# A change to a kernel

A Trainium2 kernel in raw Bass. Each change is traced through the code before it is run; then its result is given, and at the end why.

## The inputs

From the reference program:

~~~python
D_MODEL = 1024
BATCH = 1
SEQ = 512
DEPTH = 2
GRID_W = 64
CTX_LEN = 256
N_EVEN = (DEPTH + 1) // 2
N_ODD = DEPTH // 2
MLA_HEADS = 8
MLA_Q_RANK = 384
MLA_KV_RANK = 256
MLA_NOPE = 64
MLA_ROPE = 32
MLA_V = 64
MLA_QK = MLA_NOPE + MLA_ROPE
GQA_HEADS = 8
GQA_KV_HEADS = 2
GQA_DIM = 64
EVEN_SPLITS = (MLA_Q_RANK, MLA_KV_RANK, MLA_ROPE, GQA_HEADS * GQA_DIM,
               GQA_KV_HEADS * GQA_DIM, GQA_KV_HEADS * GQA_DIM)
EVEN_IN = sum(EVEN_SPLITS)
EVEN_MIX = MLA_HEADS * MLA_V + GQA_HEADS * GQA_DIM
MLSTM_HEADS = 8
MLSTM_QK = 64
MLSTM_V = 128
MLSTM_CONV = 3
MLSTM_CHUNK = 64
ODD_SPLITS = (2 * MLSTM_HEADS * MLSTM_QK, MLSTM_HEADS * MLSTM_V, MLSTM_HEADS * MLSTM_V, 4 * MLSTM_HEADS)
ODD_IN = sum(ODD_SPLITS)
D_FF = 2816
FFN_CONV = 3
Q_BLOCK = 128
ROPE_THETA = 10000.0
EPS = 1e-6
HEAD_DIM = 64
ATTN_HEADS = 8
KV_HEADS = 2
Q_PER_KV = ATTN_HEADS // KV_HEADS
ATTN_WIDTH = ATTN_HEADS * HEAD_DIM
KV_WIDTH = KV_HEADS * HEAD_DIM
WINDOW = 128
BLOCK = 128
def setup_inputs(seed=0):
    out = dict(first_inputs(seed))
    for name, value in second_inputs(seed + 1).items():
        if name != "x":
            out[name + "_2"] = value
    return out
def setup_inputs(seed=0):
    import zlib
    import numpy as np
    out = dict(_drawn_inputs(seed))
    spreads = {}
    factors = {'norm1_g': 4.199,
     'norm2_g': 2.668,
     'ffn_conv_b': 8.0,
     'mla_qa_g': 8.0,
     'mla_w_qb': 2.957,
     'mla_kva_g': 8.0,
     'mla_q_g': 8.0,
     'mla_k_g': 8.0,
     'gqa_q_g': 8.0,
     'gqa_k_g': 8.0,
     'ml_conv_b': 40.434,
     'ml_out_g': 6.998,
     'b_mod_2': 3.332,
     'g_post_2': 8.046,
     'sink_2': 24.367,
     'conv_b_2': 8.0}
    for name, (base, spread) in spreads.items():
        noise = np.random.default_rng([zlib.crc32(name.encode()), seed]).standard_normal(out[name].shape)
        drawn = base * np.exp(spread * noise) if base else spread * noise
        out[name] = __import__('jax').numpy.asarray(drawn.astype(out[name].dtype))
    for name, factor in factors.items():
        out[name] = (out[name] * factor).astype(out[name].dtype)
    return out
~~~

## The kernel

This version passes the check below. Parts that the changes do not touch are left out, as marked.

~~~python
from contextlib import ExitStack
import numpy as np
import concourse.bass as bass
from concourse import mybir
F32 = mybir.dt.float32
F32R = mybir.dt.float32r
ALU = mybir.AluOpType
AF = mybir.ActivationFunctionType
AX = mybir.AxisListType.X
P = 128
D = 1024
KD = D // P
CTX, LAT = 256, 512
TOK = CTX + LAT
# ... lines 15 to 26 left out
for _name, _w in (
    ("c", 4 * KD), ("norm1", 2 * KD), ("norm2", 2 * KD), ("ada_b", 2 * 48), ("mod_b", 2 * 24),
    ("ffn_w", 2 * 3 * FT), ("ffn_b", 2 * FT), ("qa_g", 3), ("kva_g", 2), ("mq_g", 1), ("mk_g", 1),
# ... lines 30 to 35 left out
NPARAM = _n
class Job:
    def __init__(self, kind, src, layer, k, cols, row=0, **more):
        self.kind, self.src, self.layer, self.k, self.cols, self.row = kind, src, layer, k, cols, row
# ... lines 40 to 47 left out
def ada_jobs(src, layer, blk, a, b):
    return [Job("ada", src, layer, 4, [((2 * c + q // 2) * 2 * P, 2 * P)], row=q % 2 * 4 * P, blk=blk, group=c, q=q)
            for c in range(a // 4, b // 4) for q in range(4)]
def mixed(main, extra, per=1, every=1):
    out, extra = [], list(extra)
    for i, j in enumerate(main):
        out.append(j)
# ... lines 55 to 58 left out
def ffn_jobs(layer, t0):
    out = []
    for g, (a, b) in enumerate(GROUPS):
        for i in range(a, b):
            out.append(Job("gate", "ffn_w_up", layer, KD, [(i * P, P)], t0=t0, i=i, g=g, at=i - a))
            out.append(Job("val", "ffn_w_up", layer, KD, [(FF + i * P, P)], t0=t0, i=i, g=g, at=i - a))
        for m in range(KD):
            out.append(Job("addx", "ffn_w_down", layer, b - a, [(m * P, P)], row=a * P, t0=t0, col=m,
                           blk=layer, gate=40, rhs="hid", step=("down", layer, g, m)))
    return out
def plan():
    ph = []
    ph.append(("cvec",))
    ph.append(stream(ada_jobs("ada_w", 0, 0, 0, 16)))
    ph.append(("norm", dict(id="a1", t0=0, g="norm1", gl=0, blk=0, shift=0, scale=8)))
    even = [Job("krope", "att_w_in", 0, KD, [(None, 64), (640, 32)])]
# ... lines 75 to 80 stand in the diff
    even += [Job("qk", "att_w_in", 0, KD, [(base + 512, P)], dst="GK", at=0, g="gk_g", norm="BLK64", dim=64,
# ... lines 82 to 88 stand in the diff
    even += [Job("tokmaj", "mla_w_kvb", 0, 2, [(2 * i * P + 64, 64), ((2 * i + 1) * P + 64, 64)], dst="VM",
                 at=i, width=512, rhs="hid", lo=3) for i in range(4)]
    ph.append(stream(mixed(even, ada_jobs("ada_w", 0, 0, 28, 48), 1)))
    ph.append(("attn", "even"))
    rows = [(0, 512)] + [(512 + h * 64, 64) for j in range(4) for h in (j, j + 4)]
    ph.append(stream([Job("addx", "att_w_out", 0, KD, [(m * P, P)], rows=rows, col=m, blk=0, gate=16, rhs="h",
                          step=("attout", m)) for m in range(KD)]))
    ph.append(("norm", dict(id="a2", t0=0, g="norm2", gl=0, blk=0, shift=24, scale=32)))
    ph.append(stream(mixed(ffn_jobs(0, 0), ada_jobs("ada_w", 1, 1, 0, 48), 2, 2)))
    ph.append(("norm", dict(id="b1", t0=0, g="norm1", gl=1, blk=1, shift=0, scale=8)))
# ... lines 99 to 104 left out
    ph.append(stream(odd))
    ph.append(("mlstm",))
    ph.append(stream([Job("addx", "ml_w_out", 0, KD, [(m * P, P)], col=m, blk=1, gate=16, rhs="hl", t0=CTX,
                          step=("mlout", m)) for m in range(KD)]))
    ph.append(("norm", dict(id="b2", t0=CTX, g="norm2", gl=1, blk=1, shift=24, scale=32)))
    ph.append(("reload",))
    ph.append(stream(mixed(ffn_jobs(1, CTX), ada_jobs("w_mod_2", 0, 2, 0, 24) + ada_jobs("w_mod_2", 1, 3, 0, 24), 2, 2)))
    for l in range(2):
        t0 = 0 if l == 0 else CTX
        ph.append(("norm", dict(id=f"s{l}", t0=0, g="pre_g", gl=l, blk=2 + l, shift=0, scale=8)))
        s = [Job("qk", "w_in_2", l, KD, [(j * 64, 64), ((j + 4) * 64, 64)], dst="SQT", at=j, scale=0.125, rope="G",
                 t0=t0) for j in range(4)]
        s += [Job("qk", "w_in_2", l, KD, [(512, P)], dst="SK", at=0, scale=1.0, rope="G")]
# ... lines 118 to 125 left out
        ph.append(stream(s))
        ph.append(("attn", f"win{l}"))
        ph.append(("fourier", l))
        ph.append(("merge", l))
        rows = [(h * 64, 64) for j in range(4) for h in (j, j + 4)] + [(768, 256), (512, 256)]
        ph.append(stream([Job("yout", "w_out_2", l, KD, [(m * P, P)], rows=rows, col=m, rhs="h", t0=t0)
                          for m in range(KD)]))
        ph.append(("post", l))
# ... lines 134 to 172 left out
def numbered():
    ph = plan()
# ... lines 175 to 187 left out
    return ph, [j for p in ph if p[0] == "jobs" for j in p[1]]
# ... lines 189 to 200 left out
class Engine:
# ... lines 202 to 205 left out
    def wait_ge(self, sem, value):
        if value > self.seen.get(id(sem), 0):
            self.eng.wait_ge(sem, value)
            self.seen[id(sem)] = value
    def own(self):
        return self.steps.sems[self.name], self.count
    def mark(self, *key):
        self.count += 1
        self.also(*key)
        return self.steps.sems[self.name], 1
    def also(self, *key):
        if key:
            self.steps.at[key] = (self.name, self.count)
def build_program(nc, dram, step):
# ... lines 220 to 223 left out
    def sb(name, shape, off, dt=F32):
        return nc.alloc_sbuf_tensor_at(name, shape, dt, offset=base + int(off * kb))
# ... lines 226 to 233 left out
    T = [sb(f"T{i}", [P, TOK], 173 + 3 * i)[:, :] for i in range(6)]
    TR = sb("TR", [P, 4, LAT], 191)
    rope = {"G": (TR[:, 0, :], TR[:, 1, :]), "M": (TR[0:96, 2, :], TR[0:96, 3, :])}
    CONST = sb("CONST", [P, 7, P], 199)
    IDENT, ONES, BLK64, ROTG, ROTM, GE, LE = (CONST[:, i, :] for i in range(7))
# ... lines 239 to 242 left out
    STAT = sb("STAT", [P, 64], rest + 0.0625)
# ... lines 244 to 247 left out
    EPSC = STAT[:, 60:61]
# ... lines 249 to 253 left out
    CQ = sb("CQ", [P, 3, TOK], 140)
    CKV = sb("CKV", [P, 2, TOK], 149)
    VM = sb("VM", [P, 6, 512], 140)
    GQ = sb("GQ", [P, 4, TOK], 155)
    GK = sb("GK", [P, 1, TOK], 167)
    VG = sb("VG", [P, 6, P], 170)
    MQ = sb("MQ", [96, HEADS, TOK], 24)
    MK = sb("MK", [96, HEADS, TOK], 48)
# ... lines 262 to 268 stand in the diff
    HX = sb("HX", [P, KD, LAT], 40)
    QA = sb("QA", [P, 4, 2, LAT], 56)
    LQ = sb("LQ", [P, 4, LAT], 104)
    LK = sb("LK", [P, 4, TOK], 112)
    MV = sb("MV", [P, 6, HEADS, P + 1], 124)
    OS = sb("OS", [P, KD, LAT], 148.25)
# ... lines 275 to 295 left out
    ring_of = dict(CQ=CQ, CKV=CKV, GQ=GQ, GK=GK, VG=VG, MQ=MQ, VM=VM, SQT=SQT, SK=SK, SV=SV, GA=GA,
                   UF=UF, SGF=SGF, CV=CV)
    pairs = [ctx.enter_context(nc.psum_tensor(f"pair{i}", [P, D], F32)) for i in range(3)]
    side = [ctx.enter_context(nc.psum_tensor(f"side{i}", [P, LAT], F32)) for i in range(2)]
    def sem(name):
        return ctx.enter_context(nc.semaphore(name))
    step.sems = {n: sem(n) for n in ("pe_done", "act_done", "dve_done", "pool_done")}
# ... lines 303 to 310 left out
    for j in jobs:
        offs.append(o)
        o += P * j.k * j.m
    def par(name, i=0, p=P):
        c = PARAMS[name] + i
        return PAR[0:p, c:c + 1]
# ... lines 317 to 327 left out
    def attn_pairs(which):
# ... lines 329 to 347 left out
        else:
            l = int(which[3])
            t0 = 0 if l == 0 else CTX
            for qt in range(t0 // P, 6):
# ... lines 352 to 356 left out
                if own:
                    first = [1 if i < qt else 2 for i in beside]
# ... lines 359 to 370 left out
    def attn_half(x, half):
        first = x["nt"] - x["nt"] // 2
# ... lines 373 to 380 left out
    def ln_exp(act, dst, src, dim, key):
        n = dst.shape[0]
        act.wait_ge(*act.own())
        nc.scalar.activation(dst, src, AF.Ln, bias=EPSC[0:n, :], scale=1.0 / dim).then_inc(*act.mark(*(key + ("ln",))))
        act.wait_ge(*act.own())
        nc.scalar.activation(dst, dst, AF.Exp, scale=-0.5).then_inc(*act.mark(*(key)))
# ... lines 387 to 402 left out
    def state_psum(d, t):
        n = 4 * d + t
        bank = (pairs[2][:, 0:LAT], pairs[2][:, LAT:D], side[1][:, :])[n // 3]
# ... lines 406 to 436 left out
    def mlstm_pe(pe, mm, take, free):
        for bank in (0, 1, 2, "side0", "side1"):
# ... lines 439 to 458 left out
        def falls(i, d):
            if (i, d) != (0, 0):
                pe.wait_ge(*step("qa", i - (d == 0), 1 - d))
            spread(side[0], i, d, AROW[:, 0:LAT]).then_inc(*pe.mark("ma", i, d))
# ... lines 463 to 490 left out
        def negmax(h):
            for d in range(2):
                bank = pairs[2][:, d * LAT:d * LAT + LAT]
# ... lines 494 to 500 left out
                mm(bank, MBAND[:, 0, :], MBAND[:, 1 + d, :].unsqueeze(1).to_broadcast([P, 4, P]), start=False, stop=True).then_inc(*pe.mark("mnm", h, d))
# ... lines 502 to 547 left out
        free[0] = free[1] = [("mixed", n), ("weighed", n - 1, 1)]
        free[2] = [("decay", n, d) for d in range(2)]
# ... lines 550 to 554 left out
    def gate_rows_act(act, A):
# ... lines 556 to 558 left out
        A(W[:, 0:CTX], G[:, 0:CTX], AF.Exp, bias=STAT[:, 8:9]).then_inc(*act.mark())
        for j in range(4):
            c = CTX + j * P
            A(W[:, c:c + P], G[:, c:c + P], AF.Exp, bias=STAT[:, 4 + j:5 + j]).then_inc(*act.mark())
        act.also("wrows")
        for j in range(4):
            A(AROW[:, j * P:j * P + P], nM[:, CTX + j * P:CTX + j * P + P], AF.Exp, bias=STAT[:, 12 + j:13 + j]).then_inc(*act.mark())
        A(AROW[:, LAT:LAT + 4], STAT[:, 16:20], AF.Exp).then_inc(*act.mark("arows"))
        A(T[0][:, CTX:TOK], T[0][:, CTX:TOK], AF.Exp).then_inc(*act.mark("nerows"))
    def mlstm_act(act, A):
        for i in range(4):
            for d in range(2):
                act.wait_ge(*step("mst", i, d))
                A(CST[:, i, state_from(d)[0], d, :], state_psum(d, 0), AF.Copy, scale=1.0).then_inc(*act.mark("state0", i, d))
            act.also("state0", i)
        def decays(h):
            for d in range(2):
# ... lines 576 to 579 left out
                for j in range(4):
                    A(decay_tile(h, d, j), pairs[2][:, d * LAT + j * P:d * LAT + j * P + P], AF.Exp, bias=GC[:, j, c:c + 1]).then_inc(*act.mark())
                act.also("decay", h, d)
        def rms(h):
            m = STAT[:, 32 * (h % 2) + 16:32 * (h % 2) + 20]
            for j in range(4):
                act.wait_ge(*step("mixed", h, j))
                A(LH[:, h, j * P:j * P + P], HX[:, h, j * P:j * P + P], AF.Square, accum_out=m[:, j:j + 1]).then_inc(*act.mark())
            act.wait_ge(*act.own())
            A(m, m, AF.Ln, bias=EPSC, scale=1.0 / P).then_inc(*act.mark())
            act.wait_ge(*act.own())
            A(m, m, AF.Exp, scale=-0.5).then_inc(*act.mark("hrstd", h))
# ... lines 592 to 604 left out
    def gate_rows_dve(dve, V, part):
        TT, STT, TS = V.tensor_tensor, V.scalar_tensor_tensor, V.tensor_scalar
# ... lines 607 to 609 left out
        if part == 1:
# ... lines 611 to 613 left out
            STT(F, nM, 0.0, T[5], ALU.min, ALU.subtract).then_inc(*dve.mark())
# ... lines 615 to 660 left out
    def mlstm_dve(dve, V):
        TT, STT, TS = V.tensor_tensor, V.scalar_tensor_tensor, V.tensor_scalar
        dve.wait_ge(*step("rb"))
        V.tensor_copy(RB, side[1][:, 0:32]).then_inc(*dve.mark("rbread"))
# ... lines 665 to 672 left out
        def queries(i, d):
            dve.wait_ge(*step("ma", i, d))
            TT(QA[:, i, d, :], LQ[:, i, :], side[0][:, :], ALU.mult).then_inc(*dve.mark("qa", i, d))
        def chain(i):
            dve.wait_ge(*step("rbread"))
            for n in range(3):
                for d in range(2):
# ... lines 680 to 686 left out
                    STT(CST[:, i, to, d, :], CST[:, i, j, d, :], RB[:, c:c + 1], state_psum(d, 1 + n), ALU.mult, ALU.add).then_inc(*dve.mark("link", i, d, n))
# ... lines 688 to 698 left out
        def weigh(h):
            for d in range(2):
                dve.wait_ge(*step("ms", h))
                dve.wait_ge(*step("decay", h, d))
                STT(decay(h, d), score_psum(h).rearrange("p (c x) -> p c x", c=2), 0.125, decay(h, d), ALU.mult, ALU.mult).then_inc(*dve.mark("weighed", h, d))
        def mix(h):
# ... lines 705 to 712 left out
            STT(STAT[:, st:st + 8], STAT[:, st:st + 8], -1.0, STAT[:, st:st + 8], ALU.mult, ALU.max).then_inc(*dve.mark())
# ... lines 714 to 722 left out
            for j in range(4):
                hx = HX[:, h, j * P:j * P + P]
                dve.wait_ge(*step("back", h, j))
                STT(hx, out_psum(0, j)[:, 0:P], rec[:, j:j + 1], hx, ALU.mult, ALU.add).then_inc(*dve.mark("mixed", h, j))
            dve.also("mixed", h)
        def scale(h):
# ... lines 729 to 733 left out
            dve.also("hscaled", h)
        def gate(h):
            dve.wait_ge(*step("mt", h))
            STT(OS[:, h, :], side[1][:, :], par("out_g", h), OS[:, h, :], ALU.mult, ALU.mult).then_inc(*dve.mark("hmul", h))
        def low(h):
# ... lines 739 to 743 left out
        for h in range(HEADS):
# ... lines 745 to 749 left out
            scale(h)
            if h:
                low(h - 1)
        gate(HEADS - 1)
        low(HEADS - 1)
    @block.tensor
    def _(eng):
        pe = Engine(eng, "pe_done", step)
# ... lines 758 to 764 stand in the diff
        def job(j, tokens=None, last=True):
            s = j.n % NRING
            wh, wl = ([t[:, s, k * j.m:(k + 1) * j.m] for k in range(j.k)] for t in (WH, WL))
            if j.kind == "ada":
                half, round = j.more["q"] // 2, j.more["q"] % 2
                if j.more["q"] == 0:
                    pe.wait_ge(*step("cvec", 0 if j.src == "ada_w" else 1))
                    take("side1")
                pe.wait_ge(w_loaded[s], 16 * (j.n // NRING + 1))
                for k in range(j.k):
                    strip = side[1][32 * k:32 * k + 32, half * 2 * P:half * 2 * P + 2 * P]
                    ins = mm(strip, CVP[:, round * 4 + k, :], RAW[:, s, k * j.m:(k + 1) * j.m],
                             start=round == 0, stop=round == 1, tile_position=(0, 32 * k))
                free["side1"] = [("arow", j.more["blk"], j.more["group"])]
                ins.then_inc(*pe.mark("mm", j.n))
                return
            if j.pair is None:
                j.pair = uses[0] % 2
                uses[0] += 1
                take(j.pair)
# ... lines 785 to 787 left out
            src = j.more.get("rhs", "h")
            lo = j.more.get("lo", 0)
            if src == "hid":
                rh, rl = DH, DL
            elif src == "hl":
# ... lines 793 to 795 left out
            off = 0 if src == "hl" or (src == "hid" and j.t0) else j.t0
            n = TOK - j.t0
            for c, e in tokens or [(c, min(n, c + 512)) for c in range(0, n, 512)]:
                for k in range(j.k):
                    pe_wait_rhs(j, src, k + lo, j.t0 + c, j.t0 + e)
# ... lines 801 to 804 left out
            if last:
                ins.then_inc(*pe.mark("mm", j.n))
                free[pr] = [("psum_read", j.n)]
        def pe_wait_rhs(j, src, k, a, b):
            if src == "hid" and j.kind == "addx":
                pe.wait_ge(*step("hid", j.layer, j.more["step"][2], k))
            elif src == "hid":
                pe.wait_ge(*step("low", k))
            else:
                for key in state["hready"]:
# ... lines 815 to 818 left out
        def sums(sq, ones, n, rows, key, wait):
            take(2)
# ... lines 821 to 824 left out
            ins.then_inc(*pe.mark(*key))
        def sums_of(s, first, last, key):
            mm(sum_psum(s), ONES, first, start=True, stop=False)
            mm(sum_psum(s), ONES, last, start=False, stop=True).then_inc(*pe.mark(*key))
        def sums_of_columns(s, a, b):
            for k in range(KD):
# ... lines 831 to 836 stand in the diff
            elif p[0] == "jobs":
                js = p[1]
                for j in js:
                    j.pair = None
                held = [j for j in js if j.kind != "ada"][0:2]
                normed = state["first"] and not any(j.t0 for j in held)
                state["first"] = False
                for stage, j in staged(js):
                    if stage == 0 and normed and j is held[0]:
                        job(j, [(512, TOK), (CTX, 512)], last=False)
                    elif stage == 0 and normed and j is held[1]:
                        job(j, [(512, TOK), (CTX, 512)], last=False)
                        for x in held:
                            job(x, [(0, CTX)])
                    elif stage == 0:
                        if state["columns"] and j not in held:
# ... lines 853 to 858 stand in the diff
                        if j.kind == "ada":
                            key = j.more["blk"], j.more["group"]
                            take(2)
                            pe.wait_ge(*step("arow", *key))
                            for f in range(4):
                                ins = mm(pairs[2][:, 2 * f:2 * f + 2], AR[key[0] > 0][:, f * P:f * P + P], par2("sel"), start=True, stop=True)
                            ins.then_inc(*pe.mark("acol", *key))
                            free[2] = [("mod",) + (key[0], 4 * key[1])]
                        if j.kind == "qk" and "norm" in j.more:
                            sums(T[j.alt], BLK64 if j.more["norm"] == "BLK64" else ONES, TOK, j.m, ("ss", j.n), ("sq", j.n))
                            free[2] = [("rstd", j.n, "ln")]
                        if j.kind == "tokmaj":
                            take(2)
# ... lines 872 to 875 left out
                            free[2] = [("vdone", j.n)]
                        if j.kind == "kh":
                            sums(T[j.alt], ONES, TOK, 96, ("ss", j.n), ("sq", j.n))
                            free[2] = [("rstd", j.n, "ln")]
                    if stage == 2:
                        if (j.kind == "qk") or j.kind == "krope":
                            take("side0")
# ... lines 883 to 886 left out
                            ins = mm(side[0][0:j.m, :], rot[0:j.m, 0:j.m], b[:, lat0:lat0 + LAT], start=True, stop=True)
                            ins.then_inc(*pe.mark("rot", j.n))
                            free["side0"] = [("rotread", j.n)]
            elif p[0] == "norm":
                q = p[1]
                take(2)
                if q["id"] == "s1":
                    sums_of_columns(0, CTX, TOK)
                    state["columns"] = True
                else:
                    pe.wait_ge(*step("nacc", q["id"], KD - 2))
                    for s, a, b in lat_first(q["t0"]):
                        pe.wait_ge(*step("nsq", q["id"], s, KD - 1))
                        sums_of(s, T[2][:, a:b], T[1][:, a:b], ("nss", q["id"], s))
                free[2] = [("nrstd", q["id"], s, "ln") for s, a, b in lat_first(q["t0"])]
# ... lines 902 to 916 stand in the diff
                pe.wait_ge(*step("ready", w))
                pe.wait_ge(*step("ready_act", w))
                for bank in (0, 1, 2, "side0", "side1"):
                    take(bank)
                if w != "even":
                    pe.wait_ge(*step("sinks"))
                    pe.wait_ge(*step("band", w))
                def scores(p):
                    x = prs[p]
                    pieces = []
                    for c0, n, k in x["k"]:
                        for a, b in ((c0, min(512, c0 + n)), (max(512, c0), c0 + n)):
                            if a < b:
                                whole = b - a == n
                                pieces.append((a, b, k if whole else [t[:, a - c0:b - c0] for t in k]))
# ... lines 932 to 941 left out
                    if x["split"]:
# ... lines 943 to 949 left out
                        for n, (a, b, k) in enumerate(pieces):
                            for s in range(2):
                                piece(s, a, b, k, n == 0 and x["mask"] is not None)
                                if x["wide"] > 512:
                                    first_bank(s, b)
                                    if x["L"] == 512:
                                        pe.also("s", w, p, s)
# ... lines 957 to 1068 left out
    def _(eng):
        act = Engine(eng, "act_done", step)
        A = nc.scalar.activation
# ... lines 1072 to 1083 left out
        def epilogue(j, pr):
            n = TOK - j.t0
            ps = pairs[pr][:, 0:n]
            m = j.more
            if j.kind == "ada":
                key = m["blk"], m["group"]
                if m["q"] == 3:
# ... lines 1091 to 1094 left out
                    A(AR[key[0] > 0], side[1][:, :], AF.Copy, scale=1.0).then_inc(*act.mark("arow", *key))
            elif j.kind == "keep":
                act.wait_ge(*step("mm", j.n))
                act.wait_ge(*act.own())
                A(ring_of[m["dst"]][:, m["at"], 0:n], ps, AF.Identity).then_inc(*act.mark("psum_read", j.n))
            elif j.kind == "silu":
                act.wait_ge(*step("mm", j.n))
                act.wait_ge(*act.own())
                A(ring_of[m["dst"]][:, m["at"], 0:n], ps, AF.Silu).then_inc(*act.mark("psum_read", j.n))
            elif j.kind == "krope":
                act.wait_ge(*step("mm", j.n))
                act.wait_ge(*act.own())
                A(T[4][0:96, :], pairs[pr][0:96, 0:TOK], AF.Square).then_inc(*act.mark("krsq"))
                act.wait_ge(*act.own())
                A(KR[0:96, :], pairs[pr][0:96, 0:TOK], AF.Copy, scale=1.0).then_inc(*act.mark("psum_read", j.n))
            elif j.kind == "tokmaj":
# ... lines 1111 to 1113 left out
                A(vrow(j), pairs[pr][:, 0:TOK], AF.Copy, scale=1.0).then_inc(*act.mark("vrow", j.n))
# ... lines 1115 to 1117 left out
            elif j.kind == "qk":
                act.wait_ge(*step("mm", j.n))
                if "norm" in m:
# ... lines 1121 to 1123 left out
                    A(T[j.alt][0:j.m, :], pairs[pr][0:j.m, 0:TOK], AF.Square).then_inc(*act.mark("sq", j.n))
                else:
                    act.wait_ge(*act.own())
                    A(ring_of[m["dst"]][:, m["at"], 0:n], ps, AF.Copy, scale=m["scale"]).then_inc(*act.mark("psum_read", j.n))
                    act.also("scaled", j.n)
            elif j.kind == "kh":
                act.wait_ge(*step("mm", j.n))
                act.wait_ge(*step("krsqcopy" if m["at"] < 2 else "sqfree", j.n))
                A(T[j.alt][0:64, :], pairs[pr][0:64, 0:TOK], AF.Square).then_inc(*act.mark("sq", j.n))
            elif j.kind == "gate":
# ... lines 1134 to 1138 left out
                A(T[i % 2][:, 0:n], ps, AF.Identity, scale=par("ffn_w", (j.layer * 3 + 1) * FT + i), bias=par("ffn_b", j.layer * FT + i)).then_inc(*act.mark("cmid", j.n))
# ... lines 1140 to 1146 left out
            elif j.kind == "mlqk":
# ... lines 1148 to 1152 left out
                A(T[i % 2][:, 0:n], ps, AF.Identity, scale=par("ml_w", KD + i), bias=par("ml_b", i)).then_inc(*act.mark("cmid", j.n))
                if i >= 1:
                    mlsilu(i - 1)
            elif j.kind == "osig":
# ... lines 1157 to 1159 left out
                A(OS[:, i, :], ps, AF.Sigmoid).then_inc(*act.mark("psum_read", j.n))
                if i == KD - 1:
                    nc.scalar.preload_act_table_set(LN_EXP)
            elif j.kind == "gates":
# ... lines 1164 to 1166 left out
                if r == 0:
                    act.wait_ge(*act.own())
                    A(GR[:, 0, :], rows, AF.Identity, bias=par("gate_i")).then_inc(*act.mark("psum_read", j.n))
                else:
                    act.wait_ge(*act.own())
                    A(GR[:, 1, :], rows, AF.Identity, bias=par("gate_f")).then_inc(*act.mark("psum_read", j.n))
# ... lines 1173 to 1175 left out
                    A(T[5], T[5], AF.Exp, scale=-1.0).then_inc(*act.mark())
                    act.wait_ge(*act.own())
                    A(T[5], T[5], AF.Ln, bias=1.0).then_inc(*act.mark("softplus"))
            elif j.kind == "gc":
# ... lines 1180 to 1182 left out
                A(T[m["at"]][:, 0:n], ps, AF.Silu).then_inc(*act.mark("psum_read", j.n))
                if m["at"] == 1:
                    nc.scalar.preload_act_table_set(LN_EXP)
            elif j.kind == "yout":
# ... lines 1187 to 1190 left out
                A(T[i % 2][:, 0:n], ps, AF.Square).then_inc(*act.mark("ysq", j.layer, i))
                if i == KD - 1:
                    act.also("psq", j.layer)
                A(YB[:, i, 0:n], ps, AF.Copy, scale=1.0).then_inc(*act.mark("psum_read", j.n))
        def square(q, k, col=None):
# ... lines 1196 to 1198 left out
            if k < KD - 1:
                if col:
                    act.wait_ge(*step("xcol", col.n))
                A(T[k % 2 if k else 2][:, 0:n], X[:, k, q["t0"]:TOK], AF.Square).then_inc(*act.mark("nsq", q["id"], k))
                return
            for s, a, b in lat_first(q["t0"]):
                if col and not (s and col.t0):
                    act.wait_ge(*step("xcol", col.n, s))
                A(T[1][:, a:b], X[:, k, q["t0"] + a:q["t0"] + b], AF.Square).then_inc(*act.mark("nsq", q["id"], s, k))
        def squares_of_columns(s, a, b):
            for k in range(KD):
                act.wait_ge(*step("xfin", 0, s, k))
                A(YB[:, k, a:b], X[:, k, a:b], AF.Square).then_inc(*act.mark("nsq", "s1", s, k))
# ... lines 1212 to 1221 left out
        for pi, p in enumerate(phases):
# ... lines 1223 to 1232 left out
            elif p[0] == "jobs":
                js = p[1]
                for stage, j in staged(js):
# ... lines 1236 to 1239 left out
                    if stage == 3:
                        q, k = j.sq
                        if j.kind == "addx":
                            if j.src == "ffn_w_down" and k == 0:
# ... lines 1244 to 1247 left out
                    if stage == 1:
                        if (j.kind == "qk" and "norm" in j.more) or j.kind == "kh":
# ... lines 1250 to 1252 left out
                            ln_exp(act, T[2 + j.alt][0:rows, :], pairs[2][0:rows, 0:TOK], j.more.get("dim", 96), ("rstd", j.n))
# ... lines 1254 to 1256 left out
                if nxt[0] == "attn":
                    act.also("ready_act", nxt[1])
            elif p[0] == "norm":
# ... lines 1260 to 1262 left out
                def root(s, a, b):
                    act.wait_ge(*step("nss", q["id"], s))
                    ln_exp(act, T[3][:, a:b], sum_psum(s), D, ("nrstd", q["id"], s))
# ... lines 1266 to 1269 left out
                for s, a, b in lat_first(t0):
# ... lines 1271 to 1274 left out
                    for k in range(KD):
                        t = (T[0], T[1], T[4], T[5])[k % 4]
                        act.wait_ge(*step("nmul", q["id"], s, k))
                        dst = t[:, a:b] if k in POOL_LO else HH[:, k, t0 + a:t0 + b]
                        A(dst, t[:, a:b], AF.Identity, bias=modv(q["blk"], q["shift"] + k, s)).then_inc(*act.mark())
                        if k in POOL_LO:
                            act.wait_ge(*act.own())
# ... lines 1282 to 1298 stand in the diff
                if w != "even":
                    l = int(w[3])
                    act.wait_ge(*step("mm", fkey(l)))
                    for cs in range(2):
                        act.eng.dma_start(DFL[cs][:], dram["dft_lat"][:, cs]).then_inc(dft_loaded, 16)
                    act.eng.dma_start(DFC[:], dram["dft_ctx"]).then_inc(dft_loaded, 16)
                    act.eng.dma_start(DFW[:], dram["dft_w"][l]).then_inc(dft_loaded, 16)
                def exps(p, s):
# ... lines 1307 to 1311 left out
                    A(T[2 * (p % 2) + s][:, 0:x["wide"]], pairs[s][:, 0:x["wide"]], AF.Exp, bias=STAT[:, st + 2 + s:st + 3 + s],
                      accum_out=STAT[:, st + 6 + s:st + 7 + s]).then_inc(*act.mark("exp", w, p, s))
                def evict(p, s, half):
# ... lines 1315 to 1320 left out
                    A(attn_pt(w, x, s, half), attn_turned(c)[:, 0:(b - a) * P].rearrange("p (t n) -> p t n", n=P),
                      AF.Copy, scale=1.0).then_inc(*act.mark("pte", w, c))
                def out(b):
# ... lines 1324 to 1330 left out
                    else:
                        A(OTF[:, j, qt * P:qt * P + 2 * P], attn_out(), AF.Copy, scale=1.0).then_inc(*act.mark("oread", w, b))
# ... lines 1333 to 1349 left out
            elif p[0] == "fourier":
# ... lines 1351 to 1353 left out
                for i in tiles:
# ... lines 1355 to 1358 left out
                    A(FV[:, i, :], pairs[pr][:, 0:512], AF.Copy, scale=1.0).then_inc(*act.mark("fvread", l, i))
                for f in range(2):
                    pr = uses[0] % 2
                    uses[0] += 1
                    for s, at, n in ((0, 0, LAT), (1, LAT, CTX))[0:2 - l]:
                        act.wait_ge(*step("fdft", l, f, s))
                        A(fsin(f, s), pairs[pr][:, at + n // 2 + 1:at + n], AF.Copy, scale=1.0).then_inc(*act.mark("fsin", l, f, s))
# ... lines 1366 to 1389 left out
    def _(eng):
        dve = Engine(eng, "dve_done", step)
        V = nc.vector
        TT, STT, TS = V.tensor_tensor, V.scalar_tensor_tensor, V.tensor_scalar
# ... lines 1394 to 1412 left out
        def sink_parts():
# ... lines 1414 to 1423 left out
            STT(SINKF[:, 3, 0:2 * HEADS], SINKR[:, 1, 0:2 * HEADS].bitcast(F32), IDENT[:, 1:2], SINKF[:, 2, 0:2 * HEADS], ALU.mult, ALU.add).then_inc(*dve.mark())
            dve.wait_ge(*dve.own())
            V.memset(SINKF[:, 3, 2 * HEADS:2 * HEADS + 2], 0.0).then_inc(*dve.mark())
            STT(SINKR[:, 3, 0:2 * HEADS], SINKF[:, 1, 0:2 * HEADS], IDENT[:, 2:3], SINKF[:, 3, 0:2 * HEADS], ALU.mult, ALU.add).then_inc(*dve.mark())
            dve.wait_ge(*dve.own())
            V.tensor_copy(SINKR[:, 3, 2 * HEADS:2 * HEADS + 2], SINKF[:, 3, 2 * HEADS:2 * HEADS + 2]).then_inc(*dve.mark("sinks"))
        def taps(dst, ps, t0, w0, w2, key):
            for a, b in conv_halves(t0):
                dve.wait_ge(*dve.own())
                STT(dst[:, a + 1:b], ps[:, a:b - 1], w0, dst[:, a + 1:b], ALU.mult, ALU.add).then_inc(*dve.mark())
                dve.wait_ge(*dve.own())
                STT(dst[:, a:b - 1], ps[:, a + 1:b], w2, dst[:, a:b - 1], ALU.mult, ALU.add).then_inc(*dve.mark())
            dve.also(*key)
        def epilogue(j, pr):
            n = TOK - j.t0
            ps = pairs[pr][:, 0:n]
            m = j.more
            if j.kind == "krope":
                dve.wait_ge(*step("psum_read", j.n))
                dve.wait_ge(*dve.own())
                TS(KR[0:96, :], KR[0:96, :], par("mk_g", p=96), None, ALU.mult).then_inc(*dve.mark("scaled", j.n))
# ... lines 1445 to 1453 left out
            elif j.kind == "val":
# ... lines 1455 to 1460 left out
                TT(T[2 + i % 2][:, 0:n], T[i % 2][:, 0:n], ps, ALU.mult).then_inc(*dve.mark("val", j.layer, i))
                dve.also("psum_read", j.n)
            elif j.kind == "addx":
                dve.wait_ge(*step("mm", j.n))
                for s, a, b in lat_first(j.t0):
                    x = X[:, m["col"], j.t0 + a:j.t0 + b]
                    STT(x, pairs[pr][:, a:b], modv(m["blk"], m["gate"] + m["col"], s), x, ALU.mult, ALU.add).then_inc(*dve.mark("xcol", j.n, s))
# ... lines 1468 to 1473 left out
            elif j.kind == "cc":
# ... lines 1475 to 1478 left out
                TT(CV[:, i, 0:n], CV[:, i, 0:n], ps, ALU.mult).then_inc(*dve.mark("psum_read", j.n))
                w = [par("sc_w", (l * 3 + t) * 2 + i) for t in range(3)]
                dve.wait_ge(*dve.own())
                TS(Y[:, i, 0:n], CV[:, i, 0:n], w[1], par("sc_b", l * 2 + i), ALU.mult, ALU.add).then_inc(*dve.mark())
                taps(Y[:, i, :], CV[:, i, :], j.t0, w[0], w[2], ("yconv", l, i))
            elif j.kind == "bc":
                dve.wait_ge(*step("mm", j.n))
                dve.wait_ge(*dve.own())
                TT(Y[:, m["at"], 0:n], Y[:, m["at"], 0:n], ps, ALU.mult).then_inc(*dve.mark("psum_read", j.n))
# ... lines 1488 to 1508 left out
        def add_post(l, k, s, a, b):
            t0 = 0 if l == 0 else CTX
            x = X[:, k, t0 + a:t0 + b]
            STT(YB[:, k, a:b], YB[:, k, a:b], PAB[:, s, k:k + 1], T[3][:, a:b], ALU.mult, ALU.mult).then_inc(*dve.mark())
            dve.wait_ge(*dve.own())
            TT(x, x, YB[:, k, a:b], ALU.add).then_inc(*dve.mark("xfin", l, s, k))
        def scale_stage(j):
# ... lines 1516 to 1534 left out
            if j.kind == "qk" and "norm" in m:
# ... lines 1536 to 1539 left out
                STT(ring_of[m["dst"]][0:j.m, m["at"], :], pairs[pr][0:j.m, 0:TOK], g, R[0:j.m, :], ALU.mult, ALU.mult).then_inc(*dve.mark("scaled", j.n))
                dve.also("psum_read", j.n)
            elif j.kind == "kh":
# ... lines 1543 to 1545 left out
                STT(MK[0:64, m["at"], :], pairs[pr][0:64, 0:TOK], par("mk_g", p=64), R[0:64, :], ALU.mult, ALU.mult).then_inc(*dve.mark("psum_read", j.n))
                dve.wait_ge(*dve.own())
                TT(MK[64:96, m["at"], :], KR[64:96, :], R[64:96, :], ALU.mult).then_inc(*dve.mark("kready", j.n))
        def rope_stage(j):
# ... lines 1550 to 1561 left out
            TT(t, side[0][0:rows, :], sin[0:rows, :], ALU.mult).then_inc(*dve.mark("rotread", j.n))
# ... lines 1563 to 1565 left out
        for pi, p in enumerate(phases):
# ... lines 1567 to 1569 left out
            if p[0] == "cvec":
                dve.wait_ge(*dve.own())
                V.memset(EPSC, EPS).then_inc(*dve.mark("eps"))
# ... lines 1573 to 1575 left out
                for name, dim in (("mq_g", 96), ("gq_g", 64)):
                    dve.wait_ge(*dve.own())
                    TS(par(name), par(name), float(dim ** -0.5), None, ALU.mult).then_inc(*dve.mark())
                sink_parts()
                dve.also("xready", "a1")
            elif p[0] == "jobs":
                js = p[1]
                for stage, j in staged(js):
                    if stage == 0:
# ... lines 1585 to 1601 left out
                        if j.kind == "addx":
                            dve.also("xcol", j.n)
# ... lines 1604 to 1610 left out
                if nxt and nxt[0] == "norm":
                    dve.also("xready", nxt[1]["id"])
                if nxt and nxt[0] == "attn":
                    dve.also("attn_free", nxt[1])
                    dve.also("ready", nxt[1])
            elif p[0] == "norm":
# ... lines 1617 to 1620 left out
                dve.wait_ge(*step("mod", q["blk"], q["scale"] + KD - 1))
                g = PAR[:, PARAMS[q["g"]] + q["gl"] * KD:PARAMS[q["g"]] + (q["gl"] + 1) * KD]
                for s in range(2):
                    c = modcol(q["blk"]) + 2 * q["scale"] + s
                    dve.wait_ge(*dve.own())
                    STT(AB[:, s, :], MOD[:, c:c + 2 * KD - 1:2], 1.0, g, ALU.add, ALU.mult).then_inc(*dve.mark())
                def lo(s, a, b, k):
# ... lines 1628 to 1631 left out
                    STT(HL[:, k, t0 + a:t0 + b], t[:, a:b], modv(q["blk"], q["shift"] + k, s), HH[:, k, t0 + a:t0 + b].bitcast(F32), ALU.add, ALU.subtract).then_inc(*dve.mark("hlo", q["id"], s, k))
                for s, a, b in lat_first(t0):
# ... lines 1634 to 1637 left out
                    for k in range(KD):
                        t = (T[0], T[1], T[4], T[5])[k % 4]
                        if k - 4 in POOL_LO:
                            dve.wait_ge(*step("hlo", q["id"], s, k - 4))
                        dve.wait_ge(*dve.own())
                        STT(t[:, a:b], X[:, k, t0 + a:t0 + b], AB[:, s, k:k + 1], T[3][:, a:b], ALU.mult, ALU.mult).then_inc(*dve.mark("nmul", q["id"], s, k))
                        if k >= 2:
                            lo(s, a, b, k - 2)
# ... lines 1646 to 1658 stand in the diff
                        TT(DL[:, at + k, :], src[:, k, :], DH[:, at + k, :].bitcast(F32), ALU.subtract).then_inc(*dve.mark("low", at + k))
            elif p[0] == "attn":
                w = p[1]
                prs = attn_pairs(w)
                if w != "even":
                    V.tensor_copy(BAND[:, 0, :], IDENT).then_inc(*dve.mark())
                    V.tensor_copy(BAND[:, 1:3, :], CONST[:, 5:7, :]).then_inc(*dve.mark())
                    V.tensor_copy(BAND[:, 3, :], ONES).then_inc(*dve.mark("band", w))
# ... lines 1667 to 1690 left out
                def scale(p, s):
# ... lines 1692 to 1758 left out
            elif p[0] == "merge":
# ... lines 1760 to 1762 left out
                for i, src in enumerate((Y[:, 0, :], Y[:, 1, :], UF[:, 0, :], UF[:, 1, :])):
                    dve.wait_ge(*step("mhi", l, i))
                    TT(HL[:, 4 + i, t0:TOK], src[:, 0:n], HH[:, 4 + i, t0:TOK].bitcast(F32), ALU.subtract).then_inc(*dve.mark("merged", l, 4 + i))
# ... lines 1766 to 1824 left out
    def _(eng):
# ... lines 1826 to 1828 left out
        for j in jobs:
# ... lines 1830 to 1832 left out
            src = dram["w"][offs[j.n]:offs[j.n] + P * c].rearrange("(p c) -> p c", p=P)
            eng.dma_start(RAW[:, j.n % NRING, 0:c], src).then_inc(w_loaded[j.n % NRING], 16)
# ... lines 1835 to 1842 left out
    step.known = True
# ... lines 1844 to 1884 left out
def columns(a, p=P):
    a = np.asarray(a)
    return a.reshape(-1, p).T
def lay_out(x):
    consts, rope, dft, chan = shape_constants()
    par = np.zeros((P, NPARAM), np.float32)
# ... lines 1891 to 1898 left out
    for name, src in (("norm1", "norm1_g"), ("norm2", "norm2_g"), ("ada_b", "ada_b"), ("mod_b", "b_mod_2"),
                      ("ffn_w", "ffn_conv_w"), ("ffn_b", "ffn_conv_b"), ("qa_g", "mla_qa_g"), ("kva_g", "mla_kva_g"),
                      ("ml_w", "ml_conv_w"), ("ml_b", "ml_conv_b"), ("out_g", "ml_out_g"), ("pre_g", "g_pre_2"),
                      ("post_g", "g_post_2"), ("sc_w", "conv_w_2"), ("sc_b", "conv_b_2")):
# ... lines 1903 to 1918 left out
    parts = []
# ... lines 1920 to 1942 left out
def tensors(nc, arrays):
    dram = {n: nc.dram_tensor(f"in_{n}", a.shape, F32, kind="ExternalInput").ap() for n, a in arrays.items()}
    dram["out"] = nc.dram_tensor("out_x", (D, LAT), F32, kind="ExternalOutput").ap()
# ... lines 1946 to 1950 left out
    step = Steps()
# ... lines 1952 to 1956 left out
~~~

## The check

Each version is built for the chip and then run in the instruction-level simulator with its race detector on. The run must end, and the outputs must be finite and agree with the reference within bounds. A version can fail by a data race, a semaphore race, a deadlock, NaN or inf, wrong values, a read of memory that it has not written, or a refusal by the build. The simulator fills memory that was never written with NaN and refuses most reads of bytes that still belong to an earlier tile.

## Change 1, to the kernel above

~~~diff
--- before.py
+++ after.py
@@ -75,6 +75,7 @@
     even += [Job("keep", "att_w_in", 0, KD, [(i * P, P)], dst="CQ", at=i) for i in range(3)]
     even += [Job("keep", "att_w_in", 0, KD, [(384 + i * P, P)], dst="CKV", at=i) for i in range(2)]
     ph.append(stream(even))
+    ph.append(("lownorm",))
     base = 672
     even = [Job("qk", "att_w_in", 0, KD, [(base + j * 64, 64), (base + (j + 4) * 64, 64)], dst="GQ", at=j,
                 g="gq_g", norm="BLK64", dim=64, rope="G") for j in range(4)]
@@ -82,7 +83,6 @@
                  rope="G")]
     even += [Job("tokmaj", "att_w_in", 0, KD, [(base + 640, P)], dst="VG", at=0, width=P, rhs="h")]
     ph.append(stream(mixed(even, ada_jobs("ada_w", 0, 0, 16, 28), 2)))
-    ph.append(("lownorm",))
     even = [Job("qk", "mla_w_qb", 0, 3, [(h * 96, 96)], dst="MQ", at=h, g="mq_g", norm="ONES", dim=96,
                 rope="M", rhs="hid") for h in range(HEADS)]
     even += [Job("kh", "mla_w_kvb", 0, 2, [(h * P, 64), (None, 64)], at=h, rhs="hid", lo=3) for h in range(HEADS)]
@@ -262,7 +262,10 @@
     PTE = [sb(f"PTE{i}", [P, 6, 4, P], 104 + 12 * i) for i in range(2)]
     OTF = sb("OTF", [P, 4, TOK], 128)
     KR = T[5]
-    RT_GQ = sb("RT_GQ", [P, LAT], 104)
+    RT_GQ = sb("RT_GQ", [P, LAT], 119)
+    LSQ = [sb(f"LSQ{i}", [P, TOK], 119 + 18 * i)[:, :] for i in range(2)]
+    low_squares = {"cq": T[0:3], "ckv": LSQ}
+    low_root = {"cq": GQ[:, 2, :], "ckv": GQ[:, 3, :]}
     RT_MQ = sb("RT_MQ", [P, LAT], 152)
     LH = sb("LH", [P, KD, LAT], 24, F32R)
     LL = sb("LL", [P, KD, LAT], 40, F32R)
@@ -758,7 +761,7 @@
         free = {}
         uses = [0]
         mm = nc.tensor.matmul
-        state = {"hready": [], "first": False, "columns": False}
+        state = {"hready": [], "first": False, "columns": False, "low": False}
         def take(bank):
             for key in free.pop(bank, []):
                 pe.wait_ge(*step(*key))
@@ -831,6 +834,13 @@
                 pe.wait_ge(*step("nsq", "s1", s, k))
                 ins = mm(sum_psum(s), ONES, YB[:, k, a:b], start=k == 0, stop=k == KD - 1)
             ins.then_inc(*pe.mark("nss", "s1", s))
+        def low_sums(name, parts):
+            sqs = low_squares[name]
+            for k in range(len(sqs)):
+                pe.wait_ge(*step("lsq", name, k))
+                for c, out in parts:
+                    ins = mm(out, ONES, sqs[k][:, c:c + out.shape[-1]], start=k == 0, stop=k == len(sqs) - 1, skip_group_check=True)
+            ins.then_inc(*pe.mark("lss", name))
         for p in phases:
             if p[0] == "cvec":
                 pe.wait_ge(consts_loaded, 16 * 4)
@@ -853,6 +863,14 @@
                             sums_of_columns(1, 0, CTX)
                             state["columns"] = False
                         job(j)
+                        if state["low"]:
+                            state["low"] = False
+                            for bank in (2, "side0", "side1"):
+                                take(bank)
+                            low_sums("cq", [(0, pairs[2][:, 0:LAT]), (LAT, pairs[2][:, LAT:TOK])])
+                            low_sums("ckv", [(0, side[0][:, :]), (LAT, side[1][:, 0:CTX])])
+                            free[2] = [("lrstd", "cq", "ln")]
+                            free["side0"] = free["side1"] = [("lrstd", "ckv", "ln")]
                         if j.kind == "osig" and j.more["i"] in (2, 3):
                             gate_columns_pe(pe, take, free, j.more["i"] - 2)
                     if stage == 1:
@@ -902,15 +920,7 @@
                 state["hready"] = [("hlo", q["id"], s) for s, a, b in lat_first(q["t0"])]
                 state["first"] = True
             elif p[0] == "lownorm":
-                for name, sqs in (("cq", 3), ("ckv", 2)):
-                    take(2)
-                    for k in range(sqs):
-                        pe.wait_ge(*step("lsq", name, k))
-                        for c in (0, 512):
-                            e = min(TOK, c + 512)
-                            ins = mm(pairs[2][:, c:e], ONES, T[k][:, c:e], start=k == 0, stop=k == sqs - 1, skip_group_check=True)
-                    ins.then_inc(*pe.mark("lss", name))
-                    free[2] = [("lrstd", name, "ln")]
+                state["low"] = True
             elif p[0] == "attn":
                 w = p[1]
                 prs = attn_pairs(w)
@@ -1282,17 +1292,18 @@
                             nc.scalar.copy(HH[:, k, t0 + a:t0 + b], t[:, a:b]).then_inc(*act.mark())
                         act.also("nhi", q["id"], s, k)
             elif p[0] == "lownorm":
-                for name, src, g in (("cq", CQ, "qa_g"), ("ckv", CKV, "kva_g")):
-                    nk = src.shape[1]
-                    for k in range(nk):
-                        if name == "ckv":
-                            act.wait_ge(*step("lss", "cq"))
-                        act.wait_ge(*act.own())
-                        A(T[k], src[:, k, :], AF.Square).then_inc(*act.mark("lsq", name, k))
+                for name, src in (("cq", CQ), ("ckv", CKV)):
+                    for k in range(src.shape[1]):
+                        if k == src.shape[1] - 1:
+                            act.wait_ge(*act.own())
+                        A(low_squares[name][k], src[:, k, :], AF.Square).then_inc(*act.mark("lsq", name, k))
+                for name, src in (("cq", CQ), ("ckv", CKV)):
                     act.wait_ge(*step("lss", name))
-                    act.wait_ge(*step("lowr", name))
-                    ln_exp(act, T[3], pairs[2][:, 0:TOK], nk * P, ("lrstd", name))
-                act.wait_ge(*step("low", 4))
+                    parts = [(0, TOK, pairs[2][:, 0:TOK])] if name == "cq" else [(0, LAT, side[0][:, :]), (LAT, TOK, side[1][:, 0:CTX])]
+                    for a, b, ps in parts:
+                        A(low_root[name][:, a:b], ps, AF.Ln, bias=EPSC, scale=1.0 / (src.shape[1] * P)).then_inc(*act.mark("lrstd", name, "ln"))
+                    act.wait_ge(*act.own())
+                    A(low_root[name], low_root[name], AF.Exp, scale=-0.5).then_inc(*act.mark("lrstd", name))
             elif p[0] == "attn":
                 w = p[1]
                 prs = attn_pairs(w)
@@ -1646,13 +1657,11 @@
                     lo(s, a, b, KD - 2)
                     lo(s, a, b, KD - 1)
             elif p[0] == "lownorm":
-                r = 0
                 for name, src, g, at in (("cq", CQ, "qa_g", 0), ("ckv", CKV, "kva_g", 3)):
-                    dve.also("lowr", name)
                     dve.wait_ge(*step("lrstd", name))
                     for k in range(src.shape[1]):
                         dve.wait_ge(*dve.own())
-                        STT(src[:, k, :], src[:, k, :], par(g, k), T[3], ALU.mult, ALU.mult).then_inc(*dve.mark())
+                        STT(src[:, k, :], src[:, k, :], par(g, k), low_root[name], ALU.mult, ALU.mult).then_inc(*dve.mark())
                         dve.wait_ge(*dve.own())
                         V.tensor_copy(DH[:, at + k, :], src[:, k, :]).then_inc(*dve.mark())
                         dve.wait_ge(*dve.own())
~~~

### Trace

1. Hunks in diff order.
 - plan: `("lownorm",)` moves from after the GQ/GK/VG stream to before it.
 - buffers: `RT_GQ` moves from 104 to 119; new `LSQ0` at 119 and `LSQ1` at 137 (3 KiB each); `low_squares` maps cq to T[0:3] and ckv to LSQ; `low_root` maps to GQ[:,2,:] and GQ[:,3,:].
 - PE: a `low` flag; `low_sums`; after the first stage-0 `job(j)` it sums cq into pairs[2] and ckv into side[0] and side[1]; the lownorm phase only sets the flag.
 - ACT: five squares first, then Ln and Exp per name; the waits on `lowr` and `low 4` go.
 - DVE: the `lowr` marks go, and `low_root[name]` replaces T[3].

2. Byte ranges. A [P, TOK] fp32 row is 3 KiB. CQ is 140..149, CKV 149..155, GQ 155..167, so the roots sit at 161..164 and 164..167. T[0] to T[2] are 173..182, and KR = T[5] is 188..191. LSQ0 is 119..122 and LSQ1 137..140. The declarations of DH and DL are left out. The lownorm phase uses five rows of each, 15 KiB; the 18 KiB spacing of LSQ matches two six-row buffers at 104 and 122, whose sixth rows would be LSQ0 and LSQ1. That is consistent but not printed. PTE (104..128) and OTF (128..140) belong to attention, much later.

3. Do the squares read finished CQ and CKV? Each `keep` epilogue runs `act.wait_ge(*act.own())` before its write, so the CKV1 epilogue has already waited for CQ0..CQ2 and CKV0. Squares cq 0 and 1 read waited-for data. At cq k=2 the own wait covers CKV1 as well. At ckv k=1 it is repeated. Removing the wait at k=0,1 exposes nothing.

4. PE at the first trip. The first item of `mixed(even, ada..., 2)` is the first GQ job, because `out.append(j)` puts the main job ahead of the extras. The earlier even stream set `state["first"]` to False, so `normed` is False and the plain branch runs `job(j)`. Next `take` runs on 2, side0 and side1. The next ada group opens in side1 only afterwards, and `take("side1")` there waits for ("lrstd","ckv","ln"). No open ada group is cleared by `start=True`.

5. Accumulation. cq: k=0 starts 0:512 in one bank and 512:768 in the other, k=1 adds, k=2 stops. ckv: k=0 starts side0 (512 columns) and side1 (256), k=1 stops. Each output stays within 2 KiB and each bank holds one group; the Trainium skill's PSUM page says a start clears bits over the whole bank, so one group per bank keeps the sums intact. The slices `c:c + out.shape[-1]` give 0:512 and 512:768. fp32 operands meet fp32 ONES.

6. Could the new order deadlock? ACT and DVE sit in lownorm until `lss`, which PE marks after the first job's matmuls. That job needs hready (earlier norm), its pair (keep's psum_read, issued earlier on ACT), and split weights. The engine that splits weights is not printed. A precedent exists: for norm s1 PE runs two held jobs before `sums_of_columns(1, 0, CTX)`, while the norm phase has to take that sum's root; weights of at least two jobs must therefore be ready without ACT and DVE leaving the norm. One job here asks for less. ACT's own chain is lsq for all five, lss cq, Ln, Exp, lss ckv, Ln, Exp; PE never waits for a root between cq and ckv. No cycle shows.

7. Keys. The ckv Ln runs twice and marks ("lrstd","ckv","ln") twice; `steps.at[key]` keeps the later count, so the side banks are freed after both reads. The cq Ln marks once. `act.wait_ge(*act.own())` precedes each Exp. DVE waits for ("lrstd", name), marked by the Exp, before reading the root.

8. GQ rows as scratch. ACT writes GQ[2] and GQ[3]; DVE reads them in lownorm. The later writer of those rows is DVE's `STT(ring_of[...]...)` in the jobs phase, behind all lownorm STTs; every STT is followed by `dve.wait_ge(*dve.own())` before the copy. The stage-0 ACT epilogue for normed qk writes only T[j.alt]. Scores read GQ long afterwards. The roots are overwritten only once used.

9. T reuse. The first qk Square writes T[j.alt] after mm of that job, which PE marks before `low_sums`. Can it overwrite squares still being read? ACT runs the lownorm block first and waits lss cq and lss ckv there; the squares have been read by then. T[3] no longer holds the low root, so dropping `low 4` frees nothing that is still read.

10. RT_GQ over LSQ0. The rope of the first GQ job uses data scaled after rstd, which follows ss, which PE issues after `low_sums`. LSQ0 is already consumed. CKV rows under RT_MQ (152..154) are used by MQ ropes, which lie behind `low`. VM over CQ comes behind `low` as well.

11. Does the missing barrier between the GQ stream and the MQ stream hurt? MQ0's matmul takes the pair last held by GK and waits its `psum_read`, which for normed qk is DVE's scaling; the reading of R = T[2+alt] is thereby behind it. ACT waits mm of MQ0 before writing T. MQ (24..48) is written after that matmul, behind every PE use of h.

12. krope's rope, now close to lownorm. Its stage 2 writes a temporary `t`, chosen in left-out lines. If `t` lay in T[0:3] or RT_GQ, ACT's squares would have no printed wait for that rope: PE's `take("side0")` waits rotread, but after ACT has issued. The choice is unprinted, so this is not a finding. RT_MQ is unlikely, since CKV1's keep would meet it in the code above.

13. Removed marks. `lowr` is used in the printed code only by the removed ACT wait. Ln and Exp are legal on ACT from PSUM to SBUF; the lownorm STT on DVE reads SBUF only.

14. Weighing. The riskiest new access is the overwriting of T[0:3] and LSQ while PE sums them, closed by ACT's waits on lss for both names before any later epilogue. The GQ scratch is closed by DVE order. The residual doubts are the krope temporary and the weight split. The forecast is that the version passes.

Verdict before the run: it passes the check (chance of passing: 69 in 100).

### Result

The version passed the check. It also gave the right result on a Trainium2 chip.

## Why change 1 passed

A near version failed with a data race:

~~~text
RaceCondition: Single-core race (core 0)
READ(CKV_77) without proper synchronization with prior op WRITE(CKV_77) which is Activation instruction #54, but this READ is only synchronized with Activation instructions through #53.
Prior Instruction I-14420 : ACT Activation wait:S[act_done]>=53 out=[dt.float32@CKV_77_set+768:[[1536, 128], [1, 768]]] in=[dt.float32@pair1_set:[[1024, 128], [1, 768]], 0, 1, 0] func=ActivationFunctionType.Identity  update:S[act_done]++1
Current Instruction I-14426 : ACT Activation out=[dt.float32@LSQ1_89_set:[[768, 128], [1, 768]]] in=[dt.float32@CKV_77_set+768:[[1536, 128], [1, 768]], 0, 1, 0] func=ActivationFunctionType.Square  update:S[act_done]++1
~~~

From that version to this one:

~~~diff
--- before.py
+++ after.py
@@ -1295,4 +1295,6 @@
                 for name, src in (("cq", CQ), ("ckv", CKV)):
                     for k in range(src.shape[1]):
+                        if k == src.shape[1] - 1:
+                            act.wait_ge(*act.own())
                         A(low_squares[name][k], src[:, k, :], AF.Square).then_inc(*act.mark("lsq", name, k))
                 for name, src in (("cq", CQ), ("ckv", CKV)):
~~~

The version holds. The tightest place is ACT reading what ACT has just written: the last `keep` job writes row 1 of CKV, and the lownorm squares follow on the same engine with most own-waits removed.

The near version lacks only the two lines `if k == src.shape[1] - 1:` and `act.wait_ge(*act.own())`. Its message names the pair: I-14420, Activation #54, writes `CKV_77_set+768` (row 1, since a row is 768 elements) after `act_done>=53`; I-14426 reads that row into LSQ1 and is ordered only through #53. That wait for 53 is the CKV1 epilogue's own, so CQ0 to CQ2 and CKV0 are covered and only row 1 is open.

Here the wait at cq k=2 asks for everything ACT has marked, #54 included, before the third square, and ckv k=1 asks again. The rule comes from the message: program order on ACT does not order a write before a later read; a semaphore wait does. The Trainium skill's VectorE page agrees for a same-engine read after a write, with a ScalarE accumulator case measured.

The squares are kept until PE has summed them: ACT waits ("lss", "cq") and ("lss", "ckv") before any later epilogue rewrites T.

The trace in hindsight. The forecast was right. Step 3 decided it: the CKV1 epilogue's own wait covers CQ0 to CQ2 and CKV0, and the waits at cq k=2 and ckv k=1 cover CKV1. The near version's message confirms this with #53 and #54. 

Step 14 ranks the T and LSQ overwrite as riskiest; the near run shows the sharper edge was CKV1, already closed in step 3.

Steps 2 (size of DH and DL), 6 (weight readiness) and 12 (krope's temporary) rested on left-out lines; step 11 also places h without a printed declaration. The pass settles the deadlock doubt and shows no race from the krope temporary in the simulator; the chip result was also right.

To carry over. When own-engine waits are thinned out or reads are moved up behind a producer on ScalarE, find for each read the last wait on that engine's semaphore and check that its count includes the newest write of the bytes read, not just the one before it.
